# A change to a kernel

A Trainium2 kernel in Tile. Each change is traced through the code before it is run; then its result is given, and at the end why.

## The inputs

From the reference program:

~~~python
D_MODEL = 1024
BATCH = 1
SEQ = 1024
DEPTH = 1
CONV_W = D_MODEL // 2
N_HEADS = 8
HEAD_DIM = (D_MODEL - CONV_W) // N_HEADS
ATTN_W = N_HEADS * HEAD_DIM
IN_COLS = 3 * CONV_W + 3 * ATTN_W
CONV_K = 3
D_FF = 2816
PLE_DIM = 256
DILATED_PAIRS = ((128, 1), (512, 4), (2048, 16))
BLOCK = 128
EPS = 1e-6
CHUNK = 64
Q_BLOCK = 128
HEAD_DIM_2 = 64
MIX_WIDTH = D_MODEL
A_WIDTH = MIX_WIDTH // 2
B_WIDTH = MIX_WIDTH - A_WIDTH
A_HEADS = A_WIDTH // HEAD_DIM_2
B_HEADS = B_WIDTH // HEAD_DIM_2
KV_LATENT = 128
IDX_HEADS = 4
IDX_DIM = 32
TOPK_MAX = 256
NUM_BUCKETS = 32
MAX_DISTANCE = 128
ROPE_BASE = 10000.0
RMS_EPS = 1e-6
GN_EPS = 1e-5
FFN_HIDDEN = ((-(-(8 * D_MODEL) // 3) + 255) // 256) * 256
IN_SIZES = [A_WIDTH, KV_LATENT, IDX_HEADS * IDX_DIM, IDX_DIM, IDX_HEADS,
            B_WIDTH, B_WIDTH, B_WIDTH, B_WIDTH]
IN_WIDTH = sum(IN_SIZES)
IN_OFFSETS = [int(o) for o in np.cumsum(IN_SIZES)[:-1]]
_drawn_inputs = setup_inputs
def setup_inputs(seed=0):
    out = dict(first_inputs(seed))
    for name, value in second_inputs(seed + 1).items():
        if name != "x":
            out[name + "_2"] = value
    return out
def setup_inputs(seed=0):
    import zlib
    import numpy as np
    out = dict(_drawn_inputs(seed))
    spreads = {}
    factors = {'conv_b': 8.0,
     'ffn_conv_b': 8.0,
     'g_ple': 7.038,
     'norm1_w_2': 4.484,
     'q_norm_w_2': 8.0,
     'k_norm_w_2': 8.0,
     'kv_norm_w_2': 8.0,
     'rel_bias_2': 8.0,
     'ret_gn_w_2': 8.0,
     'ret_gn_b_2': 8.0,
     'norm2_w_2': 5.919}
    for name, (base, spread) in spreads.items():
        noise = np.random.default_rng([zlib.crc32(name.encode()), seed]).standard_normal(out[name].shape)
        drawn = base * np.exp(spread * noise) if base else spread * noise
        out[name] = __import__('jax').numpy.asarray(drawn.astype(out[name].dtype))
    for name, factor in factors.items():
        out[name] = (out[name] * factor).astype(out[name].dtype)
    return out
~~~

## The kernel

This version passes the check below. Parts that the changes do not touch are left out, as marked.

~~~python
from contextlib import ExitStack
import concourse.bass as bass
from concourse import mybir
F32 = mybir.dt.float32
F32R = mybir.dt.float32r
I32 = mybir.dt.int32
BF16 = mybir.dt.bfloat16
AF = mybir.ActivationFunctionType
OP = mybir.AluOpType
AX = mybir.AxisListType
PSUM = bass.MemoryType.PSUM
DRAM = bass.MemoryType.DRAM
T = 1024
D = 1024
# ... lines 15 to 17 left out
HALF = (slice(0, 512), slice(512, 1024))
BIG = 1.0e30
class Cycle:
    def __init__(self, items):
        self.items, self.n = items, 0
    def __call__(self):
        self.n += 1
        return self.items[(self.n - 1) % len(self.items)]
class Ctx:
    def __init__(self, tc, ctx, n_units):
        self.tc, self.nc = tc, tc.nc
        self.sb = ctx.enter_context(tc.tile_pool(name="sb", bufs=1))
        self.small = ctx.enter_context(tc.tile_pool(name="small", bufs=4))
        self.ps = ctx.enter_context(tc.tile_pool(name="ps", bufs=1, space=PSUM))
        self.dr = ctx.enter_context(tc.tile_pool(name="dr", bufs=1, space=DRAM))
        self.free_units = [self.sb.ring(4096, name=f"u{i}") for i in range(n_units)]
        self.taken = {}
        self.wraw = [self.take() for _ in range(2)]
        self.whi = [self.take() for _ in range(4)]
        self.wlo = [self.take() for _ in range(4)]
        self.wn, self.early = 0, []
        self.bank = [self.ps.tile([128, 512], F32, name=f"m{i}") for i in range(8)]
        self.ring = Cycle(self.bank)
    def take(self):
        u = self.free_units.pop(0)
        self.n_taken = getattr(self, "n_taken", 0) + 1
# ... lines 44 to 49 stand in the diff
        for u in us:
            if isinstance(u, (list, tuple)):
                self.give(*u)
            else:
                self.free_units.append(self.taken.pop(id(u))[0])
    def slot(self):
        i = self.wn
        self.wn += 1
        return self.wraw[i % 2], self.whi[i % 4], self.wlo[i % 4]
    def load(self, src, cols=1024):
        s = self.slot()
        self.nc.sync.dma_start(s[0][:, :cols], src)
        return s
    def weights(self, src, cols=1024, eng=None):
        raw, hi, lo = self.early.pop(0) if self.early else self.load(src, cols)
        self.split(raw[:, :cols], hi[:, :cols], lo[:, :cols], eng)
        return hi.bitcast(F32R), lo.bitcast(F32R)
    def split(self, x, hi, lo, eng=None):
        self.nc.scalar.activation(hi.bitcast(F32R), x, AF.Copy)
        (eng or self.nc.vector).tensor_tensor(lo.bitcast(F32R), x, hi, OP.subtract)
def mm3(nc, out, w, a, first, last, skip=False):
    nc.tensor.matmul(out, w[0], a[0], start=first, stop=False, skip_group_check=skip)
    nc.tensor.matmul(out, w[0], a[1], start=False, stop=False, skip_group_check=skip)
    nc.tensor.matmul(out, w[1], a[0], start=False, stop=last, skip_group_check=skip)
# ... lines 74 to 79 left out
class Norm:
    def __init__(self, c, nfeat, gain, eps):
        self.c, self.nfeat, self.gain, self.eps = c, nfeat, gain, eps
        self.acc = None
        self.seen = [False, False]
    def add(self, x, h, tmp=None):
        c, s = self.c, HALF[h]
        if not self.seen[h]:
            self.seen[h] = True
            self.acc = c.take() if self.acc is None else self.acc
            c.nc.scalar.activation(self.acc[:, s], x[:, s], AF.Square)
            return
        t = c.take() if tmp is None else tmp
        c.nc.scalar.activation(t[:, s], x[:, s], AF.Square)
        c.nc.vector.tensor_tensor(self.acc[:, s], self.acc[:, s], t[:, s], OP.add)
        if tmp is None:
            c.give(t)
    def rstd(self, hs, ring):
        c = self.c
        nc = c.nc
        p, b = ring(), ring()
        n = 4 * len(hs)
        for j in range(n):
            o = hs[j // 4] * 512 + j % 4 * 128
            nc.tensor.matmul(p[:, j:j + 1], self.acc[:, o:o + 128], c.ones, start=True, stop=True)
        r = rsqrt(c, p[:, 0:n], n, 1.0 / self.nfeat, self.eps)
        for j in range(n):
# ... lines 107 to 112 stand in the diff
        c.nc.vector.scalar_tensor_tensor(t[:, s], x[:, s], self.gain[:, k:k + 1], rb, OP.mult, OP.mult)
        c.split(t[:, s], hi[:, s], lo[:, s], eng)
        c.give(t)
    def apply(self, xs, his, los, h, ring, rb=None):
        c = self.c
        rb = self.rstd((h,), ring)[0] if rb is None else rb
        for k, x in enumerate(xs):
            self.one(x, k, his[k], los[k], h, rb, c.nc.gpsimd if k % 2 else c.nc.vector)
        if h == 1:
            c.give(self.acc)
def pairs(his, los):
    return [(a.bitcast(F32R), b.bitcast(F32R)) for a, b in zip(his, los)]
def cols(p, s):
    return (p[0][:, s], p[1][:, s])
def conv_taps(nc, dst, src, w0, w1, s=slice(0, T)):
    for w, d in ((w1, 1), (w0, 2)):
        o = slice(max(s.start, d), s.stop)
        i = slice(o.start - d, o.stop - d)
        nc.vector.scalar_tensor_tensor(dst[:, o], src[:, i], w, dst[:, o], OP.mult, OP.add)
def ple_load(c, a):
    nc = c.nc
    c.pu, c.pw = c.takes(2), [c.slot() for _ in range(2)]
    src = a["w_ple_proj"].rearrange("u p (k e) -> u p k e", k=2)
    def p(h):
        for k in range(2):
            nc.sync.dma_start(c.pu[k][:, HALF[h]], a["pT"][k][:, HALF[h]])
    def w(u, half):
        nc.sync.dma_start(c.pw[u][0].rearrange("p (k e) -> p k e", k=2)[:, :, half], src[u][:, :, half])
    p(0)
    w(0, slice(0, 256))
    setup(c, a)
    p(1)
    w(0, slice(256, 512))
    c.x0 = c.takes(8)
    for k in range(8):
        nc.sync.dma_start(c.x0[k][:, HALF[0]], a["xT"][k][:, HALF[0]])
    w(1, slice(0, 512))
def ple_proj(c, a, ring):
    nc = c.nc
    ph, pl = c.takes(2), c.takes(2)
    def split_p(h):
        for k in range(2):
            c.split(c.pu[k][:, HALF[h]], ph[k][:, HALF[h]], pl[k][:, HALF[h]])
    def split_w(u, e):
        v = [t.rearrange("p (k e) -> p k e", k=2)[:, :, e] for t in c.pw[u]]
        c.split(*v)
    split_p(0)
    split_w(0, slice(0, 256))
    split_p(1)
    split_w(0, slice(256, 512))
    acts = pairs(ph, pl)
    w0 = c.load(a["w_qkv"][2][0])
# ... lines 165 to 192 left out
def token_major(c, src, acts, ring, evac, n=256, eng=None):
# ... lines 194 to 209 left out
def qkv_group(c, a, g, acts, ring):
# ... lines 211 to 215 left out
    def put(dst, scale, eps):
        def evac(b, q):
            us = units(dst)
            r = head_rms(c, b, 8, scale, eps).rearrange("p (t x h) -> p t x h", x=2, h=2)
            for x in range(2):
                o = us[x][:, q * 256:(q + 1) * 256].rearrange("p (t h d) -> p t h d", t=2, h=2)
                i = b.rearrange("p (t x h d) -> p t x h d", t=2, x=2, h=2)[:, :, x]
                nc.vector.tensor_tensor(o, i, r[:, :, x, :].unsqueeze(3).to_broadcast([128, 2, 2, 64]), OP.mult)
        return evac
# ... lines 225 to 260 left out
def pack_pair(c, src, hp, gain, hi, lo, ring, both=()):
# ... lines 262 to 278 left out
class Attention:
    def __init__(self, c):
        self.c = c
        self.s, self.tr, self.out = Cycle(c.bank[2:5]), Cycle(c.bank[5:7]), Cycle(c.bank[7:8])
        self.st = {}
        self.first = Cycle(c.bank[5:8])
    def logits(self, hp, qi):
# ... lines 286 to 290 left out
        ps = c.takes(2)
        for e, r in enumerate(self.low_rows):
# ... lines 293 to 295 left out
            for c0 in range(0, n, 512):
# ... lines 297 to 300 left out
                lo = r2[:, c0 // 512:c0 // 512 + 1]
# ... lines 302 to 306 left out
    def values(self, hp, qi):
        c, nc = self.c, self.c.nc
        ps = self.st.pop((hp, qi))
# ... lines 310 to 339 left out
    def run(self, filler, rates):
        units = [(h, q) for h in range(4) for q in range(8)]
        pk, due = None, 0.0
        for i in range(len(units) + 1):
            if i < len(units):
                hp, qi = units[i]
                if qi == self.pack_at and hp < 3:
                    pk = self.pack(hp + 1)
                self.logits(hp, qi)
            due += rates[min(i // 8, 3)]
            while due >= 1.0:
                next(filler, None)
                due -= 1.0
            if i:
                self.values(*units[i - 1])
            if pk is not None:
                next(pk, None)
class Attention1(Attention):
    low_rows = ROWS
    def __init__(self, c, a, ring):
        super().__init__(c)
        self.a, self.ring, self.pack_at = a, ring, 3
        self.packs = {}
        self.tabs = {}
        self.norm, self.late = Norm(c, 512, c.vec["g_out_attn"], 1e-6), []
# ... lines 365 to 371 left out
    def operands(self, hp):
        return self.packs[hp]
# ... lines 374 to 383 left out
    def sums(self):
        for y, half in self.late:
            self.norm.add(y, half)
        self.late = None
    def finish(self, hp, half, o, rb):
# ... lines 389 to 396 left out
        else:
            self.late.append((c.ya[hp], half))
        if half:
            c.give(*self.packs[hp], c.v[hp])
def mixer1(c, a, h, xs, proj, norm_x):
    acts = pairs(*h)
    ring = Cycle(c.bank[0:2])
    tabs = c.takes(2)
    c.tab = Cycle(tabs)
    c.q, c.k, c.v, c.ya = {}, {}, {}, {}
    c.yc = [c.dr.tile([128, 1024], F32, name=f"yc{j}") for j in range(4)]
    def fill():
        yield from first
        norm_c = Norm(c, 512, c.vec["g_out_conv"], 1e-6)
        cv = conv_branch(c, a, acts, ring, norm_c)
        g1 = qkv_group(c, a, 1, acts, ring)
# ... lines 413 to 418 left out
        yield from out_conv(c, a, ring, xs, norm_c, at)
        while len(c.ya) < 4:
            yield
        ya.extend(c.ya[i] for i in range(4))
        hi.extend(c.takes(4))
        lo.extend(c.takes(4))
        at.norm.apply(ya, hi, lo, 0, ring)
        yield
        yield from out_part(c, a["w_out"][1], pairs(hi, lo), ring, xs, (0,), norm, ws=ws, store=c.xf)
    norm, ws = Norm(c, D, c.vec["g_ffn"], 1e-6), {}
    ya, hi, lo = [], [], []
    first = qkv_group(c, a, 0, acts, ring)
    for i in range(17):
        next(first)
        if i in (1, 3):
            next(norm_x)
        if i >= 1:
            next(proj, None)
    filler = fill()
    at = Attention1(c, a, ring)
    for _ in at.pack(0):
        next(filler)
    at.run(filler, (2.08, 2.2, 2.5, 2.68))
    c.give(tabs)
    for _ in filler:
        pass
    ops = Operands(c, 4)
    at.norm.apply(ya, hi, lo, 1, c.ring)
    c.give(ya)
    ops.first(norm, xs, norm.rstd((0,), c.ring)[0])
    quads = Quads(c, ops, hidden_pairs(a["w_gate"], a["w_up"]))
# ... lines 450 to 458 stand in the diff
    rb = n.rstd((0, 1), ring)
    c.give(n.acc)
    for j in range(4):
        yc, p, l = c.takes(3)
        hi.append(p)
        lo.append(l)
        nc.sync.dma_start(yc, c.yc[j])
# ... lines 466 to 470 left out
    at.sums()
    yield from out_part(c, a["w_out"][0], pairs(hi, lo), ring, xs, (0, 1), load=a["xT"])
    c.give(hi, lo)
def out_part(c, src, acts, ring, xs, halves, norm=None, load=None, ks=range(4), ws=None, store=None):
    nc = c.nc
    n = len(ks)
    for u in range(4):
        if ws is None:
            w = c.weights(src[u][:, ks[0] * 256:(ks[0] + n) * 256], cols=n * 256)
        else:
            if u not in ws:
                ws[u] = c.weights(src[u])
            w = cols(ws[u], slice(ks[0] * 256, (ks[0] + n) * 256))
        for m in range(2):
            if load is not None:
                xs.append(c.take())
                nc.sync.dma_start(xs[-1], load[2 * u + m])
            for h in halves:
                b, s = ring(), HALF[h]
                for i in range(n):
                    mm3(nc, b, cols(w, slice(i * 256 + m * 128, i * 256 + m * 128 + 128)), cols(acts[ks[i]], s),
# ... lines 492 to 494 left out
                if store is not None:
                    nc.sync.dma_start(store[2 * u + m][:, s], x[:, s])
                if norm is not None:
                    norm.add(x, h)
                yield
ORDER = (1, 2, 6, 7, 5, 4, 3)
LO, HI = slice(0, 512), slice(512, 1024)
class Operands:
    def __init__(self, c, n):
        self.c, self.n = c, n
        self.u = {p: [None] * n for p in ORDER}
    def put(self, p, j, x, eng=None):
        t = self.u[p][j] = self.c.take()
        self.c.split(x, t[:, LO], t[:, HI], eng)
# ... lines 509 to 517 stand in the diff
        c = self.c
        self.gain, self.xs = norm.gain, xs
        self.t = c.takes(self.n)
        for j, t in enumerate(self.t):
# ... lines 522 to 601 stand in the diff
        if p == 2:
            return w0[:, HI]
        if p == 6:
            s = self.s[n] = c.take()
            tt(s[:, LO], w1[:, LO], w1[:, HI], OP.add)
            tt(s[:, HI], s[:, LO], w0[:, LO], OP.subtract)
            return s[:, HI]
        if p == 7:
            tt(w1[:, LO], w0[:, LO], w1[:, LO], OP.subtract)
            return w1[:, LO]
        if p == 5:
            return self.s[n][:, LO]
        if p == 4:
            return w1[:, HI]
        tt(w0[:, HI], w0[:, HI], self.s[n][:, HI], OP.subtract)
        return w0[:, HI]
    def product(self, p, bank, u):
        n = self.acts.n
        for j in range(n):
            w = tuple(u[:, o + j * 128:o + j * 128 + 128].bitcast(F32R) for o in (0, 512))
            mm3(self.c.nc, bank, w, self.acts.parts(p, j), p in (1, 2, 7) and j == 0, j == n - 1,
# ... lines 623 to 639 stand in the diff
        elif p == 5:
            tt(t[1][:, HI], bank, t[1][:, HI], OP.add)
        elif p == 4:
            tt(t[1][:, LO], bank, t[1][:, LO], OP.add)
    def gate(i, g, cc):
        def evac(p, bank):
            collect(g, p, bank)
            if conv:
                if p == 3:
                    nc.scalar.activation(g[0][:, HI], bank, AF.Copy)
                if p in (4, 3):
                    e = 1 if p == 4 else 0
                    f = 2 * i + e
                    cw, cb = conv
                    y = c.take()
# ... lines 655 to 659 left out
                    cc[e] = y
            else:
                if p == 2:
                    nc.scalar.activation(g[0][:, LO], g[0][:, LO], AF.Silu)
                    cc[0] = g[0]
                elif p == 4:
                    nc.scalar.activation(g[1], g[1], AF.Silu)
                    cc[1] = g[1]
                elif p == 3:
                    nc.scalar.activation(g[0][:, HI], bank, AF.Silu)
        return evac
    def up(i, u, cc):
        first = []
        def evac(p, bank):
            collect(u, p, bank)
            if 0 in cc and p in (2, 4) and not first:
                first.append(p)
                tt(u[0][:, LO], u[0][:, LO], cc[0][:, LO], OP.mult)
                nc.sync.dma_start(hd[i][:, 0:512], u[0][:, LO])
            if p == 4:
                tt(u[1], u[1], cc[1], OP.mult)
                nc.sync.dma_start(hd[i][:, 512:1024], u[1][:, LO])
                nc.sync.dma_start(hd[i][:, 3072:3584], u[1][:, HI])
                c.give(cc[1])
            elif p == 3:
                tt(u[0][:, HI], bank, cc[0][:, HI], OP.mult)
                c.give(cc[0])
                d, e = c.takes(2)
                tt(e[:, LO], u[0][:, HI], u[0][:, LO], OP.subtract)
                tt(d[:, LO], u[1][:, HI], e[:, LO], OP.subtract)
                tt(d[:, HI], u[1][:, HI], u[0][:, HI], OP.subtract)
                nc.sync.dma_start(hd[i][:, 1024:2048], d)
                tt(e[:, HI], u[1][:, LO], d[:, LO], OP.subtract)
                nc.sync.dma_start(hd[i][:, 2048:3072], e)
                c.give(d, e, u)
        return evac
    jobs = []
# ... lines 697 to 822 stand in the diff
            b = c.ring()
            for k in range(NK):
                mm3(nc, b, cols(w, slice(k * 128, k * 128 + 128)), cols(acts[k], s), k == 0, k == NK - 1)
            nc.scalar.activation(sg[:, s], b, AF.Sigmoid)
            nc.gpsimd.tensor_tensor(sg[:, s], sg[:, s], pp[:, s], OP.mult)
            nc.vector.tensor_tensor(xs[m][:, s], xs[m][:, s], sg[:, s], OP.add)
            c.give(pp, sg)
            nc.sync.dma_start(c.xd[m][:, s], xs[m][:, s])
            norm.add(xs[m], hh)
        norm.apply(xs, *h, hh, c.ring)
    return h
def block1(c, a):
    proj = ple_proj(c, a, Cycle(c.bank[2:5]))
    h = []
# ... lines 837 to 846 stand in the diff
    n = Norm(c, D, gain, 1e-6)
    for k in range(8):
        n.add(xs[k], 0)
        if k % 2:
            next(filler, None)
    rb, = n.rstd((0,), Cycle(c.bank[6:8]))
    next(filler, None)
    his, los = c.takes(8), c.takes(8)
    h += his, los
    n.apply(xs, his, los, 0, c.ring, rb)
# ... lines 857 to 859 left out
    ring = Cycle([c.bank[6], c.bank[5]])
    rb, = n.rstd((1,), ring)
    yield
    n.apply(xs, his, los, 1, ring, rb)
    c.give(xs)
    yield
class TopK:
    BY_DVE, BY_ACT = (7, 4, 2), (6, 5, 3)
    NONE = -3.0e38
    def __init__(self, c, ikp, iqp, iw):
        self.c, self.ikp, self.iqp, self.iw = c, ikp, iqp, iw
        u = c.takes(5)
        self.units = u
        self.s = {7: u[0], 6: u[1][:, 0:896], 5: u[2][:, 0:768], 4: u[3][:, 0:640], 2: u[3][:, 640:1024],
                  3: u[4][:, 0:512], 0: u[4][:, 512:640], 1: u[4][:, 640:896]}
        self.m0 = c.takes(2)
        self.bank = Cycle(c.bank[4:8])
    def last(self, i):
        w = 256 if i else 128
        o = (i % 4) * 256 + 256 - w
        return self.m0[i // 4][:, o:o + w]
    def run(self):
        c, nc = self.c, self.c.nc
        for i in (0, 1):
            n = 128 * (i + 1)
            m = self.last(i)
            nc.gpsimd.memset(m, 0.0)
            nc.gpsimd.memset(m[0:64, n - 64:n], BIG)
        for i in self.BY_DVE + self.BY_ACT:
            yield from self.score(i)
        c.give(self.index_units)
        yield from self.bisect()
        for i in (2, 3, 4, 5, 6, 7):
            yield from self.mask(i)
# ... lines 894 to 919 left out
        self.T, self.cg = t[:, 24:30], t[:, 30:36]
# ... lines 921 to 969 left out
    def mask(self, i):
        c, nc = self.c, self.c.nc
        j = (self.BY_DVE + self.BY_ACT).index(i)
        tau, need = self.T[:, j:j + 1], self.cg[:, j:j + 1]
# ... lines 974 to 984 left out
class Latent:
    def __init__(self, c):
        self.c = c
        self.ck, self.iq = c.takes(2)
        self.ikwu = c.take()
        self.ikw = self.ikwu[:, 0:288].rearrange("p (t e) -> p t e", t=8)
    def product(self, a, acts, ring):
        c, nc = self.c, self.c.nc
        w = [c.weights(a["w2_latent"][i, :, :(3, 3, 2)[i] * 292], cols=(3, 3, 2)[i] * 292) for i in range(3)]
        for t in range(8):
            b = ring()[:, 0:292]
            tok = slice(t * 128, t * 128 + 128)
            for k in range(NK):
                wk = cols(w[k // 3], slice((k % 3) * 292, (k % 3 + 1) * 292))
                ah, al = cols(acts[k], tok)
                nc.tensor.matmul(b, ah, wk[0], start=k == 0, stop=False)
                nc.tensor.matmul(b, ah, wk[1], start=False, stop=False)
                nc.tensor.matmul(b, al, wk[0], start=False, stop=k == NK - 1)
            nc.scalar.activation(self.ck[:, tok], b[:, 0:128], AF.Copy)
            nc.vector.tensor_copy(self.iq[:, tok], b[:, 128:256])
            nc.vector.tensor_copy(self.ikw[:, t], b[:, 256:292])
            yield
    def index(self, ring):
# ... lines 1008 to 1022 left out
        for u in range(3):
            x = c.take()
            for t in range(2):
                i = 2 + 2 * u + t
                xv = x[:, t * 512:(t + 1) * 512].rearrange("p (h s e d) -> p h s e d", h=4, s=2, e=2)
                src = self.iq[:, i * 128:(i + 1) * 128].rearrange("p (h d) -> p h d", h=4).unsqueeze(2) \
# ... lines 1029 to 1045 left out
    def keys(self, a, ring):
# ... lines 1047 to 1065 left out
        for h in range(2):
# ... lines 1067 to 1074 left out
            s4 = sq[:, 0:256].rearrange("p (t d) -> p t d", t=4)
# ... lines 1076 to 1095 left out
class Retention:
    def __init__(self, c, a, g):
        self.c, self.a, self.g = c, a, g
        self.qkv = c.dr.tile([8, 128, 768], F32, name=f"qkv{g}")
    def put(self, i, t0, src):
        dst = self.qkv[t0:t0 + 2, :, 256 * i:256 * i + 256].rearrange("t p e -> p t e")
        self.c.nc.sync.dma_start(dst, src.rearrange("p (t e) -> p t e", t=2))
# ... lines 1103 to 1130 left out
    def run(self, ring, yd):
# ... lines 1132 to 1137 left out
        def operands(t):
            x, tr = c.takes(2)
            nc.sync.dma_start(x[:, 0:768], self.qkv[t])
            q, k, v = (x[:, 256 * i:256 * i + 256] for i in range(3))
            b = ring()
            for p in range(2):
                pr = slice(p * 128, p * 128 + 128)
                nc.tensor.transpose(b[:, pr], q[:, pr], c.ident)
                nc.tensor.transpose(b[:, 256 + p * 128:384 + p * 128], k[:, pr], c.ident)
            nc.scalar.activation(tr[:, 0:512], b, AF.Copy)
            if t:
                nc.gpsimd.tensor_tensor(tr[:, 512:768], tr[:, 0:256], gq, OP.mult)
            if t < 7:
                nc.gpsimd.tensor_tensor(k, k, gk, OP.mult)
            return x, tr
# ... lines 1153 to 1168 left out
        for t in range(8):
# ... lines 1170 to 1203 left out
            if t < 7:
# ... lines 1205 to 1208 left out
                for p in range(2):
                    for e in range(2):
                        r = tops[e]
                        ps = sb[r, p * 128 + e * 64:p * 128 + e * 64 + 64]
# ... lines 1213 to 1218 left out
            s4 = st[0].rearrange("p (h d) -> p h d", h=4)
# ... lines 1220 to 1231 left out
class Attention2(Attention):
    low_rows = (slice(0, 128), slice(0, 128))
    def __init__(self, c, lat, ring):
        super().__init__(c)
        self.lat, self.ring, self.pack_at = lat, ring, 5
        self.packs, self.hi, self.lo = {}, [], []
# ... lines 1238 to 1241 left out
    def operands(self, hp):
        return self.packs[hp], (self.lat.kh, self.lat.kh), self.lat.kl
# ... lines 1244 to 1269 left out
    flip, rb = oh[:, 512:640], oh[:, 640:1024]
# ... lines 1271 to 1293 left out
def mix(*streams):
    total = max(n for _, n in streams)
    done = [0] * len(streams)
# ... lines 1297 to 1307 left out
def block2(c, a, h, out):
    nc = c.nc
    acts = pairs(*h)
    ring, side, six = Cycle(c.bank[0:2]), Cycle(c.bank[2:4]), Cycle(c.bank[2:8])
# ... lines 1312 to 1337 left out
        for hh in range(2):
# ... lines 1339 to 1359 left out
    hi, lo, xs = [], [], []
    def fill():
        yield from queries(1)
        c.give(*h)
        for j in range(4):
            t, p, l = c.takes(3)
            nc.sync.dma_start(t, yd[j])
            c.split(t, p, l)
            hi.append(p)
            lo.append(l)
            c.give(t)
        yield from out_part(c, a["w_out_2"][1], pairs(hi, lo), ring, xs, (0, 1), load=c.xd)
        c.give(hi, lo)
        yield from out_part(c, a["w_out_2"][0], pairs(at.hi[0:2], at.lo[0:2]), ring, xs, (0,), ks=(0, 1))
        while len(at.hi) < 4:
            yield
        yield from out_part(c, a["w_out_2"][0], pairs(at.hi, at.lo), ring, xs, (0,), norm, ks=(2, 3), ws=ws, store=c.xf)
        rb.extend(norm.rstd((0,), ring))
    p0, latent, first = r0.products(acts, ring), lat.product(a, acts, ring), first_gate()
    for _ in chain((latent, 4), (first, 1), (latent, 4), (first, 2)):
# ... lines 1380 to 1382 left out
    tk = lat.tk.run()
    for _ in mix((p0, 19), (tk, 23), (keys, 4), (t5_tables(c, a, side), 3)):
        pass
    for _ in mix((r1.products(acts, ring), 24), (tk, 11), (r0.run(six, yd), 34)):
# ... lines 1387 to 1389 left out
    for _ in mix((chain((queries(0), 8), (gated, 2)), 10), (tk, 10), (r1.run(six, yd), 34)):
        pass
    c.give(c.decay, c.gtab)
    c.t5 = c.takes(2)
    for u in range(2):
        nc.sync.dma_start(c.t5[u], c.t5d[u])
    at = Attention2(c, lat, ring)
    for _ in mix((at.pack(0), 2), (gated, 4), (tk, 4)):
        pass
    at.masks = tk
    norm, ws, rb = Norm(c, D, c.vec["norm2_w_2"], 1e-6), {}, []
    filler = fill()
    at.run(filler, (1.57, 1.3, 1.17, 1.38))
    for _ in filler:
        pass
    c.give(lat.kh, lat.kl, lat.v, lat.tk.units, lat.tk.m0, c.t5)
    ops = Operands(c, 4)
    ops.first(norm, xs, rb[0])
    quads = Quads(c, ops, hidden_pairs(a["w_gate_2"], a["w_up_2"]))
# ... lines 1409 to 1417 stand in the diff
        ("ret_gn_b_2", 4), ("norm2_w_2", 8), ("gchunk", 4)]
def setup(c, a):
    nc = c.nc
    c.ident = c.sb.tile([128, 128], F32, name="ident")
    nc.sync.dma_start(c.ident, a["ident"])
    c.den = c.sb.tile([128, 64], F32, name="den")
    c.state = c.sb.tile([128, 2, 64], F32, name="state")
    c.yss = c.sb.tile([128, 64], F32, name="yss")
    nv = sum(n for _, n in VECS)
    vt = c.sb.tile([128, nv], F32, name="vecs")
    nc.sync.dma_start(vt, a["vecs"])
    c.vec, o = {}, 0
    for name, n in VECS:
        c.vec[name] = vt[:, o:o + n]
# ... lines 1432 to 1437 left out
    nc.vector.tensor_scalar(c.qg, c.vec["q_norm_g"], -1.0, None, OP.mult)
    c.qg2 = c.sb.tile([128, 1], F32, name="qg2")
    nc.vector.tensor_scalar(c.qg2, c.vec["q_norm_w_2"], -1.0, None, OP.mult)
    c.gchunk = c.vec["gchunk"]
def body(tc, a, out):
    with ExitStack() as ctx:
        c = Ctx(tc, ctx, 51)
        ple_load(c, a)
        c.xd = [c.dr.tile([128, 1024], F32, name=f"xd{m}") for m in range(8)]
        c.xf = [c.dr.tile([128, 1024], F32, name=f"xf{m}") for m in range(8)]
        block2(c, a, block1(c, a), out)
def tiles_fm(w, width=128):
    import numpy as np
    K, M = w.shape
    return np.ascontiguousarray(w.reshape(K // 128, 128, M // width, width).transpose(2, 1, 0, 3)).reshape(
        M // width, 128, K // 128 * width)
def fcols(v, n=None):
    import numpy as np
    return np.ascontiguousarray(v.reshape(-1, 128).T)
def prep(i):
    import numpy as np
    i = {k: np.asarray(v) for k, v in i.items()}
    o = {}
    o["xT"] = np.ascontiguousarray(i["x"][0].T).reshape(8, 128, 1024)
    o["pT"] = np.ascontiguousarray(i["p"][0, 0].T).reshape(2, 128, 1024)
# ... lines 1463 to 1478 left out
    v.update({"norm1_w_2": fcols(i["norm1_w_2"][0]), "q_norm_w_2": np.tile(i["q_norm_w_2"][0], 2)[:, None],
              "k_norm_w_2": np.tile(i["k_norm_w_2"][0], 2)[:, None], "kv_norm_w_2": fcols(i["kv_norm_w_2"][0]),
              "ret_gn_w_2": fcols(i["ret_gn_w_2"][0]), "ret_gn_b_2": fcols(i["ret_gn_b_2"][0]),
              "norm2_w_2": fcols(i["norm2_w_2"][0])})
# ... lines 1483 to 1571 left out
~~~

## The check

Each version is built for the chip and then run in the instruction-level simulator with its race detector on. The run must end, and the outputs must be finite and agree with the reference within bounds. A version can fail by a data race, a semaphore race, a deadlock, NaN or inf, wrong values, a read of memory that it has not written, or a refusal by the build. The simulator fills memory that was never written with NaN and refuses most reads of bytes that still belong to an earlier tile. Tile gives a tile its slot at its first write; tiles of one tag take their slots in the order in which the code first writes them, while other ready work may be reordered; a deadlock over slots is found when the kernel is built. The race detector takes semaphore waits and drains, with what follows from them, as order. Queue order serves between TensorE's matmuls and transposes, except in the row-tile case below; on another engine it does not order a compute instruction's write after an earlier compute instruction's read, whatever the distance. It also counts as data races, when nothing orders them, two engines on one PSUM bank and 32-partition quadrant, reads included; two matmuls from different row tiles of one tiling mode into one bank and quadrant; and two Pool instructions in which different Q7 cores both read or both write the same 16 partitions, the cores being counted from each operand's start partition. A wait on an engine's compute instruction covers its earlier compute instructions. Most reads of SBUF or PSUM bytes last written under another tensor's name are refused, padding included.

## Change 1, to the kernel above

~~~diff
--- before.py
+++ after.py
@@ -44,6 +44,9 @@
         t = u.tile([128, 1024], F32, name=f"t{self.n_taken}")
         self.taken[id(t)] = (u, t)
         return t
+    def take_last(self):
+        self.free_units.insert(0, self.free_units.pop())
+        return self.take()
     def takes(self, n):
         return [self.take() for _ in range(n)]
     def give(self, *us):
@@ -107,6 +110,10 @@
             nc.tensor.transpose((b, p)[j // 4][:, j % 4 * 128:j % 4 * 128 + 128],
                                 r[:, j:j + 1].to_broadcast([128, 128]), c.ident)
         return (b, p)[:len(hs)]
+    def last(self, ring):
+        rb, = self.rstd((1,), ring)
+        self.c.give(self.acc)
+        return rb
     def one(self, x, k, hi, lo, h, rb, eng):
         c, s = self.c, HALF[h]
         t = c.take()
@@ -450,9 +457,7 @@
     for _ in out_part(c, a["w_out"][1], pairs(hi, lo), c.ring, xs, (1,), norm, ws=ws, store=c.xf):
         pass
     c.give(hi, lo)
-    rb = norm.rstd((1,), c.ring)[0]
-    c.give(norm.acc)
-    return quads, rb
+    return quads, norm.last
 def out_conv(c, a, ring, xs, n, at):
     nc = c.nc
     hi, lo = [], []
@@ -509,9 +514,6 @@
     def parts(self, p, j):
         t = self.u[p][j]
         return t[:, LO].bitcast(F32R), t[:, HI].bitcast(F32R)
-    def give(self):
-        for ts in self.u.values():
-            self.c.give(ts)
     def scaled(self, out, x, k, rb):
         self.c.nc.vector.scalar_tensor_tensor(out, x, self.gain[:, k:k + 1], rb, OP.mult, OP.mult)
     def first(self, norm, xs, rb):
@@ -522,80 +524,90 @@
             for k, p, s in ((j, 1, LO), (j + self.n, 2, HI)):
                 self.scaled(t[:, s], xs[k][:, LO], k, rb)
                 self.put(p, j, t[:, s], c.nc.gpsimd)
-    def second(self, rb):
+    def second(self, rb, then):
         c = self.c
         tt = c.nc.vector.tensor_tensor
         self.t2 = c.takes(self.n)
-        for j, (t, v) in enumerate(zip(self.t, self.t2)):
+        for j, v in enumerate(self.t2):
             for k, s in ((j, LO), (j + self.n, HI)):
                 self.scaled(v[:, s], self.xs[k][:, HI], k, rb)
                 c.give(self.xs[k])
+            then(j)
+        for j, (t, v) in enumerate(zip(self.t, self.t2)):
             tt(t[:, LO], v[:, LO], t[:, LO], OP.subtract)
             d = c.take()
             tt(d[:, LO], v[:, HI], t[:, LO], OP.subtract)
             tt(t[:, HI], t[:, HI], d[:, LO], OP.subtract)
-            self.put(6, j, d[:, LO], c.nc.gpsimd if j % 2 == 0 else None)
+            self.put(6, j, d[:, LO])
             c.give(d)
     def rest(self, p):
         c = self.c
         for j, (t, v) in enumerate(zip(self.t, self.t2)):
             if p == 7:
                 c.nc.vector.tensor_tensor(v[:, LO], v[:, HI], v[:, LO], OP.subtract)
-                self.put(7, j, v[:, LO], c.nc.gpsimd)
+                self.put(7, j, v[:, LO])
             elif p == 5:
-                self.put(5, j, t[:, LO], c.nc.gpsimd if j % 2 else None)
+                self.put(5, j, t[:, LO])
             else:
                 x = t if p == 4 else v
-                self.put(p, j, x[:, HI], c.nc.gpsimd if j % 2 else None)
+                self.put(p, j, x[:, HI])
                 c.give(x)
 class Quads:
-    GROUP = 3
+    GROUP = 4
     def __init__(self, c, acts, srcs):
         self.c, self.acts, self.srcs = c, acts, srcs
         self.ring = [t for p in zip(c.whi, c.wlo) for t in p]
         c.give(c.wraw)
         g = range(self.GROUP)
-        self.steps = [(n, p) for ps in ((1, 2), (6,), (7,)) for n in g for p in ps]
-        self.steps += [(n, p) for n in g for p in (5, 4, 3)]
+        self.steps = [(n, p) for ps in ((1, 2), (6,)) for n in g for p in ps]
+        self.steps += [(n, p) for i in g[::2] for p in (7, 5, 4, 3) for n in (i, i + 1)]
         self.steps += [(n, p) for n in range(self.GROUP, len(srcs)) for p in ORDER]
         self.raw, self.s, self.ops, self.done = {}, {}, [], 0
         for n in g:
-            self.load(n)
-    def load(self, n):
+            self.load(n, 0, c.take())
+    def load(self, n, i, t):
+        self.raw.setdefault(n, []).append(t)
+        self.c.nc.sync.dma_start(t, self.srcs[n][i])
+    def loads(self, n):
         if n < len(self.srcs):
-            self.raw[n] = self.c.takes(2)
-            for t, src in zip(self.raw[n], self.srcs[n]):
-                self.c.nc.sync.dma_start(t, src)
+            for i in range(2):
+                self.load(n, i, self.c.take())
     def prep(self, upto):
         while self.done < min(len(self.steps), upto):
             n, p = self.steps[self.done]
-            if (n, p) == (0, 5):
-                self.load(self.GROUP)
+            if (n, p) == (3, 3):
+                self.loads(self.GROUP)
             elif p == 1 and n >= self.GROUP:
-                self.load(n + 1)
+                self.loads(n + 1)
             u = self.ring[self.done % 8]
             self.c.split(self.operand(n, p), u[:, LO], u[:, HI])
             if p == 3:
                 self.c.give(self.raw.pop(n), self.s.pop(n))
             self.ops.append(u)
             self.done += 1
-    def run(self, jobs, rb):
-        c = self.c
-        self.prep(2 * self.GROUP)
-        self.acts.second(rb)
-        late, banks = [7, 5, 4, 3], {}
+    def run(self, jobs, rstd, last):
+        c, g = self.c, self.GROUP
+        self.prep(2 * g)
+        late, banks = {2 * g + 1: 7, 3 * g: 5, 3 * g + 2: 4, 3 * g + 4: 3}, {}
         for i, (n, p) in enumerate(self.steps):
-            self.prep(i + 8)
-            if late and n == 0 and p in (6, 7, 5, 4):
-                self.acts.rest(late.pop(0))
+            if i == 2 * g:
+                self.acts.second(rstd(Cycle([banks[0][1], banks[1][1]])),
+                                 lambda j: self.load(j, 1, c.take_last()))
+            if i >= 2 * g:
+                self.prep(i + 8)
+            if i in late:
+                self.acts.rest(late[i])
             if n not in banks:
                 banks[n] = c.ring(), c.ring()
             bank = banks[n][0 if p in (1, 6, 5, 3) else 1]
             self.product(p, bank, self.ops.pop(0))
+            if n == len(jobs) - 1:
+                c.give(self.acts.u.pop(p))
+                last(p, self)
             jobs[n](p, bank)
-        c.wraw = c.takes(2)
     def operand(self, n, p):
-        c, (w0, w1) = self.c, self.raw[n]
+        c, (w0, *rest) = self.c, self.raw[n]
+        w1 = rest[0] if rest else None
         tt = c.nc.vector.tensor_tensor
         if p == 1:
             return w0[:, LO]
@@ -623,17 +635,18 @@
                 skip=p not in (1, 2, 7))
 def hidden_pairs(w_gate, w_up):
     return [(w[2 * i], w[2 * i + 1]) for i in range(NFF // 2) for w in (w_gate, w_up)]
-def ffn(c, quads, rb, w_down, xd, norm, conv=None, out=None):
+def ffn(c, quads, rstd, w_down, xd, norm, conv=None, out=None):
     nc = c.nc
     tt = nc.vector.tensor_tensor
     hd = c.dr.tile([11, 128, 3584], F32, name="hd" + ("2" if out is not None else ""))
     def collect(t, p, bank):
         if p == 1:
-            t += c.takes(2)
+            t.append(c.take())
             nc.scalar.activation(t[0][:, LO], bank, AF.Copy)
         elif p == 2:
             tt(t[0][:, LO], bank, t[0][:, LO], OP.add)
         elif p == 6:
+            t.append(c.take())
             nc.scalar.activation(t[1][:, LO], bank, AF.Copy)
         elif p == 7:
             nc.scalar.activation(t[1][:, HI], bank, AF.Copy)
@@ -697,126 +710,145 @@
     for i in range(11):
         cc = {}
         jobs += gate(i, [], cc), up(i, [], cc)
-    quads.run(jobs, rb)
-    quads.acts.give()
-    return down(c, hd, w_down, xd, norm, out)
-def down(c, hd, w_down, xd, norm, out):
-    nc = c.nc
-    tt = nc.vector.tensor_tensor
-    n = 11
-    a, b = c.bank[0:4], c.bank[4:8]
-    xs, s4, kept = {}, [], {}
-    def raw(src, width=1024):
-        t = c.take()
-        nc.sync.dma_start(t[:, :width], src)
+    second = Down(c, hd, w_down, xd, norm, out)
+    quads.run(jobs, rstd, second.ahead)
+    return second.run()
+class Down:
+    N = 11
+    def __init__(self, c, hd, w_down, xd, norm, out):
+        self.c, self.hd, self.w, self.xd, self.norm, self.out = c, hd, w_down, xd, norm, out
+        self.a, self.b = c.bank[0:4], c.bank[4:8]
+        self.seq = [(s, j) for s in range(len(STAGES)) for j in range(self.N)]
+        self.xs, self.s4, self.kept, self.x, self.v, self.loaded = {}, [], {}, {}, {}, 0
+    def dma(self, t, src):
+        self.c.nc.sync.dma_start(t, src)
         return t
-    def loads(stage, j):
-        o = sum(len(s) for s in STAGES[:stage]) * 512
-        x = raw(hd[j][:, o:o + 512 * len(STAGES[stage])], 512 * len(STAGES[stage]))
+    def ahead(self, p, quads):
+        c = self.c
+        if p == 1:
+            self.ring_x = Cycle(c.takes(6))
+            self.load(2)
+        elif p == 6:
+            self.load(3)
+            o = quads.done % 8
+            self.ring = Cycle(c.takes(4) + quads.ring[o:] + quads.ring[:o])
+    def load(self, upto):
+        c = self.c
+        while self.loaded < min(upto, len(self.seq)):
+            stage, j = self.seq[self.loaded]
+            need = 2 if stage in (1, 2) else 1
+            if len(self.x) + len(self.v) + need > len(self.ring_x.items):
+                return
+            self.loaded += 1
+            o = sum(len(s) for s in STAGES[:stage]) * 512
+            width = 512 * len(STAGES[stage])
+            if stage == 0:
+                self.kept[j] = self.dma(c.take(), self.w[j][0])
+            elif stage < 3:
+                self.v[stage, j] = self.dma(self.ring_x(), self.w[j][1])
+            x = self.ring_x()
+            self.dma(x[:, :width], self.hd[j][:, o:o + width])
+            self.x[stage, j] = x[:, :width]
+    def parts(self, x):
+        h, l = self.ring(), self.ring()
+        n = x.shape[1]
+        self.c.split(x, h[:, :n], l[:, :n])
+        return h, l
+    def operands(self, stage, j):
+        c = self.c
+        tt = c.nc.vector.tensor_tensor
+        x, v = self.x.pop((stage, j)), self.v.pop((stage, j), None)
         if stage == 0:
-            kept[j] = raw(w_down[j][0])
-            return x, None
-        return x, raw(w_down[j][1]) if stage < 3 else None
-    def load_x(m, halves):
-        xs[m] = xs.get(m) or c.take()
-        nc.sync.dma_start(xs[m][:, halves], xd[m][:, halves])
-    early = [loads(0, j) for j in range(2)]
-    extra = c.takes(4)
-    ring = Cycle(extra + [t for p in zip(c.whi, c.wlo) for t in p])
-    def parts(x, width):
-        h, l = ring(), ring()
-        c.split(x[:, :width], h[:, :width], l[:, :width])
-        return h, l
-    def operands(stage, j):
-        x, w = early.pop(0) if early else loads(stage, j)
-        width = 512 * len(STAGES[stage])
-        if stage == 0:
-            r = parts(kept[j], width), parts(x, width)
-        elif stage == 1:
+            return self.parts(self.kept[j]), self.parts(x)
+        if stage == 1:
             if j % 2 == 0:
-                s4.append(c.take())
-            u, v, w = kept.pop(j), w, c.take()
+                self.s4.append(c.take())
+            u, w = self.kept.pop(j), c.take()
             tt(w[:, LO], v[:, LO], v[:, HI], OP.add)
             tt(w[:, LO], w[:, LO], u[:, LO], OP.subtract)
             tt(w[:, HI], u[:, LO], v[:, LO], OP.subtract)
-            tt(s4[j // 2][:, HALF[j % 2]], u[:, HI], w[:, LO], OP.subtract)
-            c.give(u, v)
-            r = parts(w, width), parts(x, width)
+            tt(self.s4[j // 2][:, HALF[j % 2]], u[:, HI], w[:, LO], OP.subtract)
+            r = self.parts(w), self.parts(x)
             c.give(w)
-        elif stage == 2:
-            tt(w[:, LO], w[:, LO], w[:, HI], OP.add)
-            r = parts(w, width), parts(x, width)
-            c.give(w)
+            if j < 4:
+                self.xs[2 * j + 1] = self.dma(u, self.xd[2 * j + 1])
+            else:
+                c.give(u)
+            return r
+        if stage == 2:
+            tt(v[:, LO], v[:, LO], v[:, HI], OP.add)
+            return self.parts(v), self.parts(x)
+        return self.parts(self.s4[j // 2][:, HALF[j % 2]]), self.parts(x)
+    def product(self, j, i, m, p, ops):
+        w, x = ops
+        bank = (self.b if p in (2, 7, 4) else self.a)[m]
+        lo = slice(i * 512 + m * 128, i * 512 + m * 128 + 128)
+        mm3(self.c.nc, bank, [t[:, lo].bitcast(F32R) for t in w], [t[:, HALF[i]].bitcast(F32R) for t in x],
+            p in (1, 2, 7) and j == 0, j == self.N - 1, skip=p not in (1, 2, 7))
+    def add(self, t, h, bank, done=True):
+        nc, x = self.c.nc, self.xs[t][:, HALF[h]]
+        nc.vector.tensor_tensor(x, bank, x, OP.add)
+        if done:
+            if self.norm is not None:
+                self.norm.add(self.xs[t], h)
+            else:
+                nc.sync.dma_start(self.out[t][:, HALF[h]], x)
+    def sums(self, stage):
+        if stage == 0:
+            order = [(2 * m, 0, self.a[m], False) for m in range(4)] + [(2 * m, 0, self.b[m], True) for m in range(4)]
+        elif stage == 1:
+            order = [(2 * m + 1, h, b[m], False) for h, b in ((0, self.a), (1, self.b)) for m in range(4)]
         else:
-            r = parts(s4[j // 2][:, HALF[j % 2]], width), parts(x, width)
-        c.give(x)
-        return r
-    def product(j, i, m, p, ops, last=False):
-        w, x = ops
-        bank = (b if p in (2, 7, 4) else a)[m]
-        lo = slice(i * 512 + m * 128, i * 512 + m * 128 + 128)
-        mm3(nc, bank, [t[:, lo].bitcast(F32R) for t in w], [t[:, HALF[i]].bitcast(F32R) for t in x],
-            p in (1, 2, 7) and j == 0, j == n - 1, skip=p not in (1, 2, 7))
-    def add(t, h, bank, done=True):
-        x = xs[t][:, HALF[h]]
-        tt(x, bank, x, OP.add)
-        if done:
-            if norm is not None:
-                norm.add(xs[t], h)
+            order = [(2 * m + 1, h, b[m], True) for h, b in ((1, self.a), (0, self.b)) for m in range(4)]
+        for o in order:
+            self.add(*o)
+    def run(self):
+        c, n = self.c, self.N
+        extra = self.ring.items[:4]
+        for stage, ps in enumerate(STAGES):
+            tail = []
+            for j in range(n):
+                at = stage * n + j
+                self.load(at + 6)
+                ops = self.operands(stage, j)
+                if stage == 3 and j >= n - 3:
+                    tail.append((j, ops))
+                    continue
+                for i, p in enumerate(ps):
+                    for m in range(4):
+                        self.product(j, i, m, p, ops)
+                if stage == 0 and j in (4, 5, 6, 7):
+                    t = 2 * (j - 4)
+                    self.xs[t] = c.take()
+                    self.dma(self.xs[t][:, LO], self.xd[t][:, LO])
+                elif stage == 2 and j in (4, 5, 6, 7):
+                    t = 2 * (j - 4)
+                    self.dma(self.xs[t][:, HI], self.xd[t][:, HI])
+                elif stage == 3 and j == 3 and self.norm is not None:
+                    xl = [self.xs[m] for m in range(8)]
+                    nh, nl = c.takes(8), c.takes(8)
+                    self.norm.apply(xl, nh, nl, 0, Cycle(self.b))
+            if stage < 3:
+                self.sums(stage)
             else:
-                nc.sync.dma_start(out[t][:, HALF[h]], x)
-    for stage, ps in enumerate(STAGES):
-        tail = []
-        for j in range(n):
-            ops = operands(stage, j)
-            if stage == 3 and j >= n - 3:
-                tail.append((j, ops))
-                continue
-            for i, p in enumerate(ps):
                 for m in range(4):
-                    product(j, i, m, p, ops)
-            if stage == 0 and j in (4, 5, 6, 7):
-                load_x(2 * (j - 4), HALF[0])
-            if stage == 1 and j in (4, 5, 6, 7):
-                load_x(2 * (j - 4) + 1, slice(0, T))
-            if stage == 2 and j in (4, 5, 6, 7):
-                load_x(2 * (j - 4), HALF[1])
-        if stage == 0:
-            for m in range(4):
-                add(2 * m, 0, a[m], False)
-            for m in range(4):
-                add(2 * m, 0, b[m])
-        elif stage == 1:
-            for m in range(4):
-                add(2 * m + 1, 0, a[m], False)
-            for m in range(4):
-                add(2 * m + 1, 1, b[m], False)
-        elif stage == 2:
-            for m in range(4):
-                add(2 * m + 1, 1, a[m])
-            for m in range(4):
-                add(2 * m + 1, 0, b[m])
-            if norm is not None:
-                nh, nl = c.takes(8), c.takes(8)
-                xl = [xs[m] for m in range(8)]
-                norm.apply(xl, nh, nl, 0, Cycle(b))
-        else:
-            for m in range(4):
-                for j, ops in tail:
-                    product(j, 0, m, 3, ops)
-                add(2 * m, 1, a[m])
-    c.give(extra, s4)
-    if norm is None:
-        return None
-    norm.apply(xl, nh, nl, 1, Cycle(b))
-    return xl, (nh, nl)
+                    for j, ops in tail:
+                        self.product(j, 0, m, 3, ops)
+                    self.add(2 * m, 1, self.a[m])
+        c.give(extra, self.s4, self.ring_x.items)
+        c.wraw = c.takes(2)
+        if self.norm is None:
+            return None
+        return xl, (nh, nl), lambda: self.norm.apply(xl, nh, nl, 1, Cycle(self.b))
 STAGES = ((1, 2), (6, 7), (5, 4), (3,))
-def ple(c, a, xs, h, norm):
+def ple(c, a, xs, h, norm, second):
     nc = c.nc
     acts = pairs(*h)
     for hh in range(2):
         s = HALF[hh]
         for m in range(8):
+            if (hh, m) == (0, 2):
+                second()
             w = c.weights(a["w_ple_gate"][m])
             pp, sg = c.takes(2)
             nc.sync.dma_start(pp[:, s], c.pp[m][:, s])
@@ -837,10 +869,10 @@
     norm = norm_in(c, h, c.x0, c.vec["g_mix"], proj)
     next(norm)
     xs = []
-    quads, rb = mixer1(c, a, h, xs, proj, norm)
-    xs, h = ffn(c, quads, rb, a["w_down"], c.xf, Norm(c, D, c.vec["g_ple"], 1e-6),
+    quads, rstd = mixer1(c, a, h, xs, proj, norm)
+    xs, h, second = ffn(c, quads, rstd, a["w_down"], c.xf, Norm(c, D, c.vec["g_ple"], 1e-6),
                 conv=(c.vec["ffn_conv_w"], c.vec["ffn_conv_b"]))
-    h = ple(c, a, xs, h, Norm(c, D, c.vec["norm1_w_2"], 1e-6))
+    h = ple(c, a, xs, h, Norm(c, D, c.vec["norm1_w_2"], 1e-6), second)
     c.give(xs)
     return h
 def norm_in(c, h, xs, gain, filler):
@@ -1409,9 +1441,7 @@
     for _ in out_part(c, a["w_out_2"][0], pairs(at.hi, at.lo), c.ring, xs, (1,), norm, ws=ws, store=c.xf):
         pass
     c.give(at.hi, at.lo)
-    rb = norm.rstd((1,), c.ring)[0]
-    c.give(norm.acc)
-    ffn(c, quads, rb, a["w_down_2"], c.xf, None, out=out)
+    ffn(c, quads, norm.last, a["w_down_2"], c.xf, None, out=out)
 VECS = [("g_mix", 8), ("conv_w", 12), ("conv_b", 4), ("q_norm_g", 1), ("k_norm_g", 1), ("g_out_conv", 4),
         ("g_out_attn", 4), ("g_ffn", 8), ("ffn_conv_w", 66), ("ffn_conv_b", 22), ("g_ple", 8),
         ("norm1_w_2", 8), ("q_norm_w_2", 1), ("k_norm_w_2", 1), ("kv_norm_w_2", 1), ("ret_gn_w_2", 4),
~~~

### Trace

1. Hunks in order.
- `Ctx.take_last` moves the newest free unit to the front and takes it.
- `Norm.last` is half-1 `rstd` plus `give(self.acc)`. It replaces the inline pair in `mixer1` and `block2`, so both now pass a function.
- `Operands.give` goes. `second(rb, then)` calls `then(j)` after giving two `xs` units. All the splits in `second` and `rest` after it move from Pool to the vector engine.
- `Quads`: `GROUP` goes from 3 to 4, with a new `steps` order, second halves of the weights loaded late, `rstd` run inside `run`, and `late` keyed by step number.
- `ffn.collect` takes `t[1]` at p 6 instead of p 1. `gate` and `up` are not in any hunk.
- `down` becomes class `Down`, with a six-unit `ring_x`, early loads from `hd`, and `xs` in kept units.
- `ple` calls `second()` at (0, 2). `block1` and `block2` pass the new arguments.

2. Step list by hand, `GROUP = 4`, 22 sources.
- Steps 0 to 7: (0,1)(0,2)(1,1)(1,2)(2,1)(2,2)(3,1)(3,2).
- Steps 8 to 11: (0..3, 6).
- Steps 12 to 19: (0,7)(1,7)(0,5)(1,5)(0,4)(1,4)(0,3)(1,3).
- Steps 20 to 27: the same for n = 2, 3.
- Steps 28 to 153: n = 4..21, each in `ORDER` 1,2,6,7,5,4,3.

`late = {9: 7, 12: 5, 14: 4, 16: 3}`. Operand 6 is made by `second` at step 8, 7 before its use at 12, 5 before 14, 4 before 16, 3 before 18. Every activation part exists before its product.

3. Is `w1` there when the prep reads it? `prep(8)` covers only p 1 and 2, which read `w0`. At i = 8, `second` runs `self.load(j, 1, c.take_last())` for j = 0..3, filling `raw[j][1]`. Only then does `prep(16)` reach p 6 and 7. `self.t2` has `n = 4` entries, which matches `GROUP = 4`. Closed by the order of the two `if` lines.

4. Does the operand ring get overwritten early? `u = self.ring[self.done % 8]`. At i = 8 the prep writes slots 0..7, and products 0..7 have been issued. At a middle trip, i = 50, it preps step 57 into slot 1, last used by step 49, which is also issued. Tile orders the rewrites after those reads. Closed.

5. PSUM banks of `rstd`. Four quads take 4 × 2 = 8 banks. At step 8, `banks[0][1]` and `banks[1][1]` hold p-2 sums already added into `t[0][:, LO]`. Their next matmul is p 7 with j = 0, and `mm3` gives it `start=True`, because p is in `(1, 2, 7)`. The p-6 product accumulates in `banks[n][0]`, which `rstd` does not touch. The Trainium skill's page on PSUM says a `first_mm` clears the bits of its whole bank and quadrants. No open group lives in those two banks, so nothing is lost. `rb` is read by `scaled` inside `second`, traced before step 13 rewrites that bank.

6. Do the evacuations still work in the new order? In block 1 `conv` is set, so `gate` takes its conv branch:
- `if p in (4, 3):` with `e = 1 if p == 4 else 0` and `cc[e] = y`.
So `cc[1]` appears at the gate's p 4 and `cc[0]` only at its p 3. `up` reads them:
- `if 0 in cc and p in (2, 4) and not first:` multiplies `u[0][:, LO]` by `cc[0][:, LO]` and writes `hd[i][:, 0:512]`.
- `if p == 4:` needs `cc[1]`.
- `elif p == 3:` needs `cc[0]`.

By hand for i = 0 (gate n = 0, up n = 1):
- Step 3, (1,2): `cc` is empty, the block is skipped.
- Step 16, (0,4): `cc = {1: y}`.
- Step 17, (1,4): `0 in cc` is false, so the block is skipped again. `cc[1]` is there, so columns 512:1024 and 3072:3584 are written.
- Step 18, (0,3): `cc[0] = y`.
- Step 19, (1,3): p is 3, not in `(2, 4)`. The product of `u[0][:, LO]` with `cc[0][:, LO]` never happens, and `hd[0][:, 0:512]` is never written.

Is there another writer of those columns? The printed DMAs into `hd[i]` cover 0:512, 512:1024, 1024:2048, 2048:3072 and 3072:3584, and only the skipped block names 0:512. Lines 655 to 659, inside `gate` between `y = c.take()` and `cc[e] = y`, are left out. `cc[0]` could not be ready at p 4 anyway, because `g[0][:, HI]` is filled from the p-3 bank.

7. Comparison with the old order. There the group ended with `for n in g for p in (5, 4, 3)`, so (0,3) came before (1,4), and `0 in cc` held at the up's p 4. The new interleave `for n in (i, i + 1)` puts (1,4) before (0,3). The same happens for n = 2, 3 (i = 1) at steps 25 and 26. For n >= 4 the whole gate precedes the up, so the write happens at p 2. Hence exactly `hd[0][:, 0:512]` and `hd[1][:, 0:512]` are missing in block 1. In block 2 `conv` is None, `cc[0] = g[0]` is set at p 2, and step 3 finds it.

8. Who reads the missing columns? `Down.ahead(1)` calls `self.load(2)`: stage 0, `o = 0`, `width = 1024`, `self.dma(x[:, :width], self.hd[j][:, o:o + width])` for j = 0, 1. Both DMAs copy the unwritten 0:512. `hd` is a DRAM tile of its own name in a pool with `bufs=1`, partly written, so the build has a writer to order the read after. The bytes have no earlier owner visible, so they hold the NaN fill. If that read passes, `parts(x)` would split them, and `product(j, 0, m, 1, ops)` would put NaN into all four `a` banks, which `sums(0)` would add into `xs`. Also, `e[:, LO]` uses the unmultiplied `u[0][:, LO]`, and through it so do `d[:, LO]` and `e[:, HI]`, giving wrong finite values in 1024:1536 and 2048:3072.

9. Remaining places, briefly.
- `ring_x` of 6: `need` and `len(self.x) + len(self.v)` bound the live units, so an unread unit is not rewritten.
- `quads.done % 8` = 154 % 8 = 2 at (21,6). Rotating from slot 2 starts the down ring at the oldest unit, and `parts` runs only after `quads.run`.
- `c.give(self.acts.u.pop(p))` comes after the last product of p, n = 21.
- Odd `xs` land in `u`, whose readers, the `tt` lines, are traced before the DMA.
- Banks `b` in stage 3 are idle after `sums(2)`, so `apply` may use them. `second()` in `ple` mixes `Cycle(self.b)` with `c.ring`, ordered by Tile.
- The unit total cannot be formed, since takes stand in omitted lines.

10. Weighing. No race or slot cycle shows in the printed lines. The skipped write in step 6 is certain on every schedule. It is met at the first loads of the down projection in block 1, and its likely effect is NaN from the fill spreading into every later value. The root is a read of never-written DRAM, so a refusal at that read is the near alternative. With the fill as described, the forecast is NaN on the way to the output.

Verdict before the run: it produces NaN or inf (chance of passing: 4 in 100).

### Result

The version produced NaN or inf.

~~~text
NonfiniteError: hd_4704 has 65536 nan elements, 50%
~~~

## Trying a fix

Step 6 found it: `hd_4704` is the `hd` read of step 8, 128 × 1024 elements, of which the unwritten 0:512 make 65536, or 50%. A repair can run the skipped block at the up's p 3; widening its condition leaves `steps` and `late` alone.

~~~diff
--- before.py
+++ after.py
@@ -686,5 +686,5 @@
         def evac(p, bank):
             collect(u, p, bank)
-            if 0 in cc and p in (2, 4) and not first:
+            if 0 in cc and p in (2, 3, 4) and not first:
                 first.append(p)
                 tt(u[0][:, LO], u[0][:, LO], cc[0][:, LO], OP.mult)
~~~

At the up's p 3, `cc[0]` exists in both blocks, so the block runs before `e` and `d` read `u[0][:, LO]` and before `c.give(cc[0])`. `first` keeps it single elsewhere. It takes no unit or bank. The remaining risk is a fault that the NaN hid in `Down.run`: its rings, kept units and delayed `second()` were not reached with finite data. The printed bounds there hold, so a pass is more likely than not. Chance of passing: 82 in 100.

The patched version passed the check.

The run confirms that the widened condition ends the NaN and that the finished outputs agree within bounds; it was not run on a chip. The patch cures the fault: the product and the missing write now happen, and the new step order stays whole. It gives up nothing. Reordering `steps` was another place. The message names no instruction, but 65536 elements at 50% make a read of 128 × 1024 elements, and of the printed reads of `hd` only the stage 0 loads for j = 0 and 1 hold the unwritten columns; which of the two it was is not shown.

## Why change 1 failed

The rule comes from the code: every column of `hd` that is read needs a write that ran. A chip would be harmed too: it would read whatever that DRAM held, and columns 1024:1536 and 2048:3072 of `hd[0]` and `hd[1]` would be built from `u[0][:, LO]` without the factor.

The trace in hindsight. The forecast was right, by the real cause. Steps 6 and 7 decided it, with the exact steps 17 and 18, 25 and 26, and step 8 named the load that reads the gap.

One false statement, without effect: step 1, "All the splits in `second` and `rest` after it move from Pool". With four parts per operand, 12 of the 20 moved; for operand 6 the odd j, and for 5, 4 and 3 the even j, were already on the vector engine. Two more are also off, without effect: step 1's "`xs` in kept units" holds only for the odd tiles, and in step 9 the down ring starts with the four units of `c.takes(4)`, the oldest slot coming after them.

The first result settles step 10's alternative: the failure is reported as NaN, not as a refused read. NaN reaching the `a` banks and `xs` in step 8 was not shown. Step 9 formed no unit total because of left-out lines; the patched version's pass shows that the units suffice for the build, and that the places which step 9 held to be sound pass the check. Step 6 rightly set 655 to 659 aside.

To carry over. When a change reorders steps whose callbacks test shared state such as `0 in cc`, replay every callback in the new order, for each setting of a flag like `conv`, and check that each conditional write still fires once, ahead of its readers.
